# A change to a kernel

A Trainium2 kernel in Tile. Each change is traced through the code before it is run; then its result is given, and at the end why.

## The inputs

From the reference program:

~~~python
D_MODEL = 1024
BATCH = 1
SEQ = 1024
DEPTH = 2
GRID_W = 64
CTX_LEN = 256
HEAD_DIM = 64
ROPE_THETA = 10000.0
NORM_EPS = 1e-6
Q_BLOCK = 128
D_FF = 4 * D_MODEL
N_MOD = 6
MIX_HALF = D_MODEL // 2
GLA_HEADS = 4
GLA_DV = MIX_HALF // GLA_HEADS
GLA_DK = GLA_DV // 2
GLA_RANK = 16
GLA_NORMALIZER = 16.0
GLA_CHUNK = 64
GLA_QK = GLA_HEADS * GLA_DK
GLA_V = GLA_HEADS * GLA_DV
GQA_HEADS = MIX_HALF // HEAD_DIM
GQA_KV_HEADS = 2
HY_CH = MIX_HALF
HY_ORDER = 2
HY_SHORT = 3
HY_BANDS = 16
HY_EMB = 2 * HY_BANDS + 1
HY_FFN = 64
HY_TARGET = 1e-2
HY_FAST_PCT = 0.3
HY_SLOW_PCT = 1.5
HY_COLS = (HY_ORDER + 1) * HY_CH
DIFF_HEADS = MIX_HALF // (2 * HEAD_DIM)
DIFF_QK = DIFF_HEADS * 2 * HEAD_DIM
DIFF_V = DIFF_HEADS * 2 * HEAD_DIM
EVEN_COLS = 2 * GLA_QK + 2 * GLA_V + 2 * GLA_RANK + (GQA_HEADS + 2 * GQA_KV_HEADS) * HEAD_DIM
EVEN_MIX = GLA_V + GQA_HEADS * HEAD_DIM
ODD_COLS = HY_COLS + 2 * DIFF_QK + DIFF_V
ODD_MIX = HY_CH + DIFF_V
~~~

The reference program's inputs, by name, type and shape:

~~~text
x: float32 [1, 1024, 1024]
c: float32 [1, 1024]
ctx: float32 [1, 256, 1024]
c_ctx: float32 [1024]
w_ada: float32 [2, 1024, 6144]
b_ada: float32 [2, 6144]
norm_g: float32 [2, 4, 1024]
w_mlp_in: float32 [2, 1024, 4096]
w_mlp_out: float32 [2, 4096, 1024]
ev_w_in: float32 [1, 1024, 2336]
ev_w_lr: float32 [1, 2, 16, 256]
ev_b_lr: float32 [1, 2, 256]
ev_gla_g: float32 [1, 128]
ev_qk_g: float32 [1, 2, 64]
ev_w_out: float32 [1, 1024, 1024]
od_w_in: float32 [1, 1024, 3072]
od_conv_w: float32 [1, 3, 1536]
od_conv_b: float32 [1, 1536]
od_f_w1: float32 [1, 33, 64]
od_f_b1: float32 [1, 64]
od_f_w2: float32 [1, 64, 64]
od_f_b2: float32 [1, 64]
od_f_w3: float32 [1, 64, 2048]
od_hy_bias: float32 [1, 2, 512]
od_lam: float32 [1, 4, 64]
od_diff_g: float32 [1, 128]
od_w_out: float32 [1, 1024, 1024]
~~~

## The kernel

This version passes the check below. Parts that the changes do not touch are left out, as marked.

~~~python
from contextlib import ExitStack
import math
import concourse.bass as bass
import concourse.tile as tile
from concourse import mybir
from concourse._compat import with_exitstack
F32 = mybir.dt.float32
FR = mybir.dt.float32r
U32 = mybir.dt.uint32
ACTF = mybir.ActivationFunctionType
ALU = mybir.AluOpType
AX = mybir.AxisListType
PSUM = bass.MemoryType.PSUM
DRAM = bass.MemoryType.DRAM
D = 1024
KT = 8
DFF = 4096
NF = DFF // 128
NC_T = 2
NX_T = 8
NT = NC_T + NX_T
# ... lines 22 to 26 left out
def f(ap):
    return ap.bitcast(F32)
def setup(g, stack, tc, ins):
# ... lines 30 to 35 left out
    g.dram = stack.enter_context(tc.tile_pool(name="dscr", bufs=1, space=DRAM))
# ... lines 37 to 59 left out
def banks(g, st, name, **bufs):
    g.ps = st.enter_context(g.tc.tile_pool(name=name, bufs=1, space=PSUM, reuse_waits="tile"))
    g.ps_bufs = bufs
def psa(g, shape, dt=F32, name="pa", tag="tr"):
    return g.ps.tile(shape, dt, name=name, tag=tag, bufs=g.ps_bufs[tag])
def psb(g, name="pb"):
    return psa(g, [128, 1024], name=name, tag="pb")
def split(g, hi, lo, src):
    g.nc.scalar.activation(hi, src, ACTF.Copy)
    g.nc.vector.tensor_tensor(lo, src, f(hi), op=ALU.subtract)
def mm3(g, out, terms):
    nc = g.nc
    n = len(terms)
    for i, (ah, al, bh, bl) in enumerate(terms):
        nc.tensor.matmul(out, ah, bh, start=(i == 0), stop=False)
        nc.tensor.matmul(out, ah, bl, start=False, stop=False)
        nc.tensor.matmul(out, al, bh, start=False, stop=(i == n - 1))
# ... lines 77 to 87 left out
MODS = {2: ("G", 1), 3: ("B", None), 4: ("A", 2), 5: ("G", 3), 0: ("B", None), 1: ("A", 0)}
def pipelined(items):
    live = []
    items = iter(items)
    while True:
        item = next(items, None)
        if item is not None:
            live.append([list(item), ()])
        if not live:
            return
        for it in reversed(live):
# ... lines 99 to 113 stand in the diff
        else:
            nc.vector.tensor_tensor(r[0:n], r[0:n], gr[0:n], op=ALU.mult)
    return r
def w_ada(g, layer, j, kt):
    return g.i["w_ada"][layer, kt * 128:(kt + 1) * 128, j * D:(j + 1) * D]
def ada_first(g, pool):
    nc = g.nc
    out = []
    for j in (1, 0):
        ps = psb(g, "ada_ps")
        for kt in range(KT):
            w = g.wt.tile([128, D], F32, name="w_ada", tag=("whi", "wlo")[kt % 2])
            nc.sync.dma_start(out=w, in_=w_ada(g, 0, j, kt))
# ... lines 127 to 133 stand in the diff
            for h in range(2):
                sl = slice(h * 512, h * 512 + 512)
                nc.tensor.matmul(ps[:, sl], g.sel[:, s, :], r[:, sl], start=True, stop=True)
            o = pool.tile([128, D], F32, name=f"mod{j}{s}")
# ... lines 138 to 146 stand in the diff
            w = pool.tile([128, D], F32, name="w_ada", tag="w_ada", bufs=3)
            nc.sync.dma_start(out=w, in_=w_ada(g, layer, j, kt))
            for s in range(n):
                if kt == 0:
                    nc.vector.tensor_scalar(acc[s], w, g.sc[:, 0, s:s + 1], None, op0=ALU.mult)
                else:
                    nc.vector.scalar_tensor_tensor(acc[s], w, g.sc[:, kt, s:s + 1], acc[s], op0=ALU.mult, op1=ALU.add)
            yield
        ps = psb(g, "ada_ps")
        for s in range(n):
            hi = pool.tile([128, D], FR, name="ada_hi", tag="ada_hi")
            lo = pool.tile([128, D], FR, name="ada_lo", tag="ada_lo")
            nc.scalar.activation(hi, acc[s], ACTF.Copy)
            nc.gpsimd.tensor_tensor(lo, acc[s], f(hi), op=ALU.subtract)
            for h in range(2):
                sl = slice(h * 512, h * 512 + 512)
                for w, x in enumerate((hi, lo)):
                    nc.tensor.matmul(ps[0:n, sl], g.cols[:, s, 0:n], x[:, sl],
                                     start=(s == 0 and w == 0), stop=(s == n - 1 and w == 1))
        r = mod_rows(g, pool, layer, j, ps, n)
        m = g.dram.tile([n, D], F32, name=f"mods{layer}{j}")
        nc.sync.dma_start(out=m, in_=r[0:n])
        g.mods[layer, j] = m
        yield
def mod(g, pool, layer, j, streams, name="mod", **kw):
    out = []
    for s in streams:
        o = pool.tile([128, D], F32, name=name, **kw)
        g.nc.sync.dma_start(out=o, in_=g.mods[layer, j][s:s + 1, :].partition_broadcast(128))
        out.append(o)
    return out
def weave(main, *others):
    due = [0.0] * len(others)
    for _ in main:
        for i, (gen, rate) in enumerate(others):
            due[i] += rate
            while due[i] >= 1.0:
                due[i] -= 1.0
                next(gen, None)
    for gen, _ in others:
        for _ in gen:
            pass
def pre_norm(g, pool, x_t, a, b):
    nc = g.nc
    h = pool.tile([128, D], F32, name="pn_h", tag="tmp", bufs=3)
    ss = g.small.tile([128, 1], F32, name="pn_ss", tag="pn_ss")
    nc.scalar.activation(h, x_t, ACTF.Square, accum_out=ss)
    r = rstd(g, ss, 1, D)
    nc.vector.scalar_tensor_tensor(h, x_t, r, a, op0=ALU.mult, op1=ALU.mult)
    nc.gpsimd.tensor_tensor(h, h, b, op=ALU.add)
    return h
class FeatT:
# ... lines 199 to 205 left out
    def dst(self, t, k0, nk):
        if t < NC_T:
            sl = slice(t * 128, t * 128 + 128)
            return self.c[:, k0:k0 + nk, 0, sl], self.c[:, k0:k0 + nk, 1, sl]
        hi, lo = self.x[(t - NC_T) // 4]
        sl = slice((t - NC_T) % 4 * 128, (t - NC_T) % 4 * 128 + 128)
        return hi[:, k0:k0 + nk, sl], lo[:, k0:k0 + nk, sl]
    def lhs(self, t, kt):
        if t < NC_T:
            sl = slice(t * 128, t * 128 + 128)
            return self.c[:, kt, 0, sl], self.c[:, kt, 1, sl]
        hi, lo = self.x[(t - NC_T) // 4]
        sl = slice((t - NC_T) % 4 * 128, (t - NC_T) % 4 * 128 + 128)
        return hi[:, kt, sl], lo[:, kt, sl]
def to_feat(g, ft, t, src, k0=0, nk=KT):
    nc = g.nc
    for q in range(0, nk, 4):
        ps = psa(g, [128, 4, 128], name="tr_ps")
        for k in range(4):
            nc.tensor.transpose(ps[:, k, :], src[:, (q + k) * 128:(q + k + 1) * 128], g.ident)
        hi, lo = ft.dst(t, k0 + q, 4)
        split(g, hi, lo, ps)
def w_tiles(g, w, pieces, n):
    nc = g.nc
    out = []
    for k2 in range(KT // 2):
        raw = g.raw.tile([128, 2, n], F32, name="w_raw", tag="raw")
        o = 0
        for c0, width in pieces:
            nc.sync.dma_start(
                out=raw[:, :, o:o + width],
                in_=w[k2 * 256:(k2 + 1) * 256, c0:c0 + width].rearrange("(k p) c -> p k c", p=128))
            o += width
        hi = g.wt.tile([128, 2, n], FR, name="w_hi", tag="whi")
        lo = g.wt.tile([128, 2, n], FR, name="w_lo", tag="wlo")
        split(g, hi, lo, raw)
# ... lines 242 to 255 stand in the diff
    c, x = ap
    if t < NC_T:
        return c[t * 128:(t + 1) * 128, :]
    return x[(t - NC_T) * 128:(t - NC_T + 1) * 128, :]
GQA_Q = 1568
GQA_KV = 2080
# ... lines 262 to 267 stand in the diff
    g.p0 = [g.dram.tile([128, GQA_Q], F32, name=f"p0_{t}") for t in range(NT)]
    g.gq = [g.dram.tile([128, 8, 128], F32, name=f"gq_{t}") for t in range(NT)]
    g.gk = g.dram.tile([128, 4, NT * 128], F32, name="gk")
# ... lines 271 to 287 stand in the diff
        nc.sync.dma_start(out=gk, in_=g.i["ev_qk_g"][0, 1:2, :].partition_broadcast(128))
        tabs = rope_tables(g, pr, "tq")
        def head_prep(src, nh, t, gain):
            r = head_rstd(g, pr, src, nh, 64)
            nc.vector.tensor_tensor(src, src, r.unsqueeze(2).to_broadcast([128, nh, 64]), op=ALU.mult)
            nc.gpsimd.tensor_tensor(src, src, gain.unsqueeze(1).to_broadcast([128, nh, 64]), op=ALU.mult)
            if t < NC_T:
                return src
            return rope(g, pr, src, nh, tabs[0][:, t - NC_T, :], tabs[1][:, t - NC_T, :])
        def keep(c0):
# ... lines 298 to 338 stand in the diff
    t2 = pool.tile([128, NX_T, 64], F32, name=f"{name}2")
    nc.sync.dma_start(out=t1, in_=g.i["k_cos"].rearrange("(t p) d -> p t d", p=128))
    nc.sync.dma_start(out=t2, in_=g.i["k_sin"].rearrange("(t p) d -> p t d", p=128))
    return t1, t2
def rope(g, pool, src, nh, t1, t2):
    nc = g.nc
    o = pool.tile([128, nh, 64], F32, name="rp_o", tag=f"rp_o{nh}")
    u = pool.tile([128, nh, 64], F32, name="rp_u", tag=f"rp_u{nh}")
    nc.vector.tensor_tensor(o, src, t1.unsqueeze(1).to_broadcast([128, nh, 64]), op=ALU.mult)
    sv = src.rearrange("p h (i two) -> p h i two", two=2)
    uv = u.rearrange("p h (i two) -> p h i two", two=2)
    tv = t2.rearrange("p (i two) -> p i two", two=2)
    for k in range(2):
        nc.gpsimd.tensor_tensor(uv[:, :, :, k], sv[:, :, :, 1 - k],
                                tv[:, :, k].unsqueeze(1).to_broadcast([128, nh, 32]), op=ALU.mult)
    nc.gpsimd.tensor_tensor(o, o, u, op=ALU.add)
    return o
def head_rstd(g, pool, src, nh, dim):
    nc = g.nc
    sq = pool.tile([128, nh, dim], F32, name="hr_sq", tag=f"hr_sq{nh}")
    nc.scalar.activation(sq, src, ACTF.Square)
# ... lines 360 to 362 left out
def scores(g, q_t, k_w, has_x):
    nc = g.nc
    sc = psa(g, [128, 256], name="s_ctx", tag="sc")
# ... lines 366 to 385 left out
def gqa(g, y_put):
    nc = g.nc
    with ExitStack() as st:
# ... lines 389 to 391 left out
        pr = st.enter_context(g.tc.tile_pool(name="gq_pr", bufs=2))
# ... lines 393 to 396 left out
        kTs = kv.tile([128, 4, NT * 128], FR, name="kT")
        nc.sync.dma_start(out=f(kTs), in_=g.gk)
        kT = [[kTs[:, 2 * h + w, :] for w in range(2)] for h in range(2)]
        v = kv.tile([128, NT, 2, 2, 64], FR, name="gq_v")
        nc.sync.dma_start(out=f(v).rearrange("p t h w d -> p t (h w d)"), in_=g.gv)
        def prep_q(t):
            qT = pr.tile([128, 8, 128], FR, name="qT", tag="qT")
            nc.sync.dma_start(out=f(qT), in_=g.gq[t])
            return qT
# ... lines 406 to 476 left out
def gla(g, st, y_put):
    nc = g.nc
    cs = st.enter_context(g.tc.tile_pool(name="gl_c", bufs=1, reuse_waits="tile"))
    wk = st.enter_context(g.tc.tile_pool(name="gl_w", bufs=2, reuse_waits="tile"))
# ... lines 481 to 504 left out
    slot = [cs.tile([128, 2, 4, 128], F32, name=f"slot{t}") for t in range(NT)]
# ... lines 506 to 511 left out
    def load(t, b):
        p = wk.tile([128, 512], F32, name="gl_qk", tag="gl_qk", bufs=3)
        nc.sync.dma_start(out=p, in_=g.p0[t][:, 0:512])
        lr = wk.tile([128, 32], F32, name="gl_lr", tag="gl_lr")
        nc.sync.dma_start(out=lr, in_=g.p0[t][:, 1536:1568])
        return t, b, p, lr
    def decay(t, b, p, lr):
# ... lines 519 to 521 left out
        gk = psa(g, [128, 512], name="gk_ps", tag="ac")
# ... lines 523 to 527 left out
        nc.vector.scalar_tensor_tensor(la, gk, 0.0, la, op0=ALU.min, op1=ALU.subtract)
        return t, b, p, la
    def weights(t, b, p, la):
# ... lines 531 to 550 left out
    def turn(t, b, eb, ei, ee, qi):
# ... lines 552 to 639 left out
    def norm(t, sg, o):
        r = head_rstd(g, wk, o, 4, 128)
        for h in range(4):
            nc.vector.scalar_tensor_tensor(sg[:, h, :], o[:, h, :], r[:, h:h + 1], sg[:, h, :],
                                           op0=ALU.mult, op1=ALU.mult)
        y_put(t, 0, sg.rearrange("p h e -> p (h e)"))
    nc.vector.memset(slot[0][0:64, 0], 0.0)
    nc.vector.memset(slot[NC_T - 1][64:128, 1], 0.0)
    yield
    order = list(reversed(range(NC_T))) + list(reversed(range(NC_T, NT)))
    yield from pipelined((lambda t=t, n=n: load(t, n % 2), decay, weights, turn, inner, states)
                         for n, t in enumerate(order))
    yield from pipelined((lambda t=t: forward(t), outer, norm) for t in range(NT))
def post_norm(g, parts, x_t, gate, tmp, junk=None):
    junk = tmp if junk is None else junk
# ... lines 655 to 657 left out
    for i, (y, c0) in enumerate(parts):
        w = y.shape[-1]
        nc.scalar.activation(junk[:, c0:c0 + w], y, ACTF.Square, accum_out=ss[:, i:i + 1])
    if n == 2:
        nc.vector.tensor_tensor(ss[:, 2:3], ss[:, 0:1], ss[:, 1:2], op=ALU.add)
    r = rstd(g, ss[:, 2:3] if n == 2 else ss[:, 0:1], 1, D)
    for y, c0 in parts:
        w = y.shape[-1]
        nc.vector.scalar_tensor_tensor(tmp[:, c0:c0 + w], y, r, gate[:, c0:c0 + w], op0=ALU.mult, op1=ALU.mult)
    nc.gpsimd.tensor_tensor(x_t, x_t, tmp, op=ALU.add)
# ... lines 668 to 674 stand in the diff
        half[t] = pool.tile([128, 512], F32, name=f"oph{t}")
        nc.scalar.copy(half[t], ps)
    def second(t, ps):
        x_t = pool.tile([128, D], F32, name="x_in", tag="x_in", bufs=3)
# ... lines 679 to 687 stand in the diff
    w2 = g.i["w_mlp_out"][layer]
    NB = DFF // 256
    acc = {t: pool.tile([128, D], F32, name=f"acc{t}") for t in range(NC_T, NT)}
    cacc = [psb(g, "cacc") for _ in range(NC_T)] if has_ctx else None
    groups = (["c"] if has_ctx else []) + [0, 1]
    wts = {}
    gates = []
    def weights(b):
        up, dn = [], []
        for i in range(2):
            fi = 2 * b + i
            for dst in (up, dn):
                raw = g.raw.tile([128, KT, 128], F32, name="w_raw", tag="raw")
                if dst is up:
                    src = w1[:, fi * 128:(fi + 1) * 128].rearrange("(k p) c -> p k c", p=128)
                else:
                    src = w2[fi * 128:(fi + 1) * 128, :].rearrange("p (k c) -> p k c", c=128)
                nc.sync.dma_start(out=raw, in_=src)
                hi = g.wt.tile([128, KT, 128], FR, name="w_hi", tag="whi")
                lo = g.wt.tile([128, KT, 128], FR, name="w_lo", tag="wlo")
                split(g, hi, lo, raw)
                dst.append((hi, lo))
        wts[b] = up, [tuple(x.rearrange("p k c -> p (k c)") for x in d) for d in dn]
    def up(b, gr, i):
        h1, l1 = wts[b][0][i]
        ps = psa(g, [128, 512], name="up_ps", tag="ac")
# ... lines 714 to 716 left out
        if gr == "c":
            n = 256
            for kt in range(KT):
# ... lines 720 to 734 left out
    def down(b, gr, hid):
        last = b == NB - 1
        for i in range(NC_T if gr == "c" else 4):
# ... lines 738 to 740 left out
            for c in range(2):
                cs = slice(c * 512, c * 512 + 512)
                ps = psa(g, [128, 512], name="dn_ps") if wide is None else wide[:, cs]
                for k, ((hi, lo), (h2, l2)) in enumerate(zip(hid, wts[b][1])):
                    first = k == 0 and (gr != "c" or b == 0)
# ... lines 746 to 755 left out
            if wide is not None and gr != "c":
                if b == 0:
                    nc.scalar.copy(acc[t], wide)
                else:
                    nc.vector.tensor_tensor(acc[t], wide, acc[t], op=ALU.add)
            if last:
                if not gates:
                    gates.extend(mod(g, pool, layer, 5, range(1 + has_ctx), name="gate", tag="gate", bufs=2))
                x_t = g.raw.tile([128, D], F32, name="x_in", tag="raw")
                nc.sync.dma_start(out=x_t, in_=x_rows(x_src, t))
                y = cacc[i] if gr == "c" else acc[t]
                tmp = pool.tile([128, D], F32, name="po_t", tag="ctmp")
                post_norm(g, [(y, 0)], x_t, gates[1 if gr == "c" else 0], tmp if gr == "c" else y, tmp)
                sink(t, x_t)
    steps = [(b, gr) for b in range(NB) for gr in groups]
    weights(0)
    prev = None
    for b, gr in steps:
        if gr == groups[-1] and b + 1 < NB:
            weights(b + 1)
        hid = [up(b, gr, i) for i in range(2)]
        if prev:
            down(*prev)
        prev = (b, gr, hid)
    down(*prev)
class Scratch:
    def __init__(self, g, name):
        self.t = [g.dram.tile([128, D], F32, name=f"{name}_{t}") for t in range(NT)]
def layer0_tail(g, y_of, ft, sink):
    nc = g.nc
# ... lines 786 to 803 stand in the diff
GB = 16
def in_proj1(g, ft, src):
    nc = g.nc
    w = g.i["od_w_in"][0]
    g.dq = g.dram.tile([128, 2, 4, 2, 512], F32, name="dq")
    g.dk = g.dram.tile([128, 8, NT * 128], F32, name="dk")
# ... lines 810 to 865 stand in the diff
            for i in range(4):
                u = cvp.tile([128, 1026], F32, name="hy_u", tag="hy_u", bufs=2)
                nc.gpsimd.memset(u[:, 0:1], 0.0)
                nc.gpsimd.memset(u[:, 1025:1026], 0.0)
                for gr in range(2):
                    ps = psa(g, [128, 512], name="hy_ps", tag="ac")
                    xh, xl = ft.x[gr]
                    mm3(g, ps, [(wt[kt][0][:, i * 128:(i + 1) * 128], wt[kt][1][:, i * 128:(i + 1) * 128],
                                 xh[:, kt, :], xl[:, kt, :]) for kt in range(KT)])
                    nc.scalar.copy(u[:, 1 + gr * 512:513 + gr * 512], ps)
                cv = cvp.tile([128, 1024], F32, name="hy_cv", tag="hy_cv", bufs=5)
# ... lines 877 to 879 left out
                nc.vector.scalar_tensor_tensor(cv, u[:, 2:1026], cw[:, c, 2:3], cv, op0=ALU.mult, op1=ALU.add)
                cvs.append(cv)
            for tt in range(NX_T):
                ps = psa(g, [128, 512], name="cv_ps")
                for i in range(4):
# ... lines 885 to 891 stand in the diff
    two_pi = 2.0 * math.pi
    c1 = 6.28125
    c2 = two_pi - c1
    with g.tc.tile_pool(name="hyh", bufs=1, reuse_waits="tile") as p:
# ... lines 896 to 906 left out
        def sine(dst, ps, b, n):
# ... lines 908 to 917 left out
            g.last_sin = nc.scalar.activation(dst, a, ACTF.Sin)
        h1 = p.tile([64, 1024], F32, name="h1")
        h2 = p.tile([128, 1024], F32, name="h2")
        for s in range(2):
            sl = slice(s * 512, s * 512 + 512)
            ps = psa(g, [128, 512], name="hh_ps")
# ... lines 924 to 935 left out
def split_dram(g, pool, src, n, name):
    d = g.dram.tile([128, n, 2, 128], F32, name=name)
    for b in range(0, n, 4):
        raw = pool.tile([128, 4, 128], F32, name="sd_raw", tag="hy_b", bufs=2)
# ... lines 940 to 944 left out
def const_split(g, pool, src, shape, name):
    raw = pool.tile(shape, F32, name=f"{name}_raw", tag="cs_raw")
# ... lines 947 to 951 left out
class Spectra:
# ... lines 953 to 965 left out
    def first(self, t2, terms):
# ... lines 967 to 972 left out
    def tile(self, name, dt=F32, bufs=2):
        return self.pool.tile([128, HY], dt, name=name, tag=name, bufs=bufs)
    def load(self, gi):
        g, nc = self.g, self.g.nc
        bt = self.tile("hy_b")
        nc.sync.dma_start(out=bt, in_=self.a[gi * 8:gi * 8 + 8].rearrange("k c t x -> k (c t) x"))
        hi, lo = self.tile("hy_bh", FR), self.tile("hy_bl", FR)
        split(g, hi, lo, bt)
        return hi, lo
    def group(self, mat, hl):
        ps = psa(self.g, [128, HY], name="sp_ps", tag="hy")
# ... lines 984 to 989 left out
def hy_filters(g, pool):
# ... lines 991 to 1006 left out
    def taps_first(o):
# ... lines 1008 to 1010 left out
        raw = pool.tile([128, 1024], F32, name="w3_raw", tag="w3_raw")
        for k in range(2):
            nc.sync.dma_start(out=raw[k * 64:(k + 1) * 64, :], in_=g.i["od_f_w3"][0, :, o * 1024:(o + 1) * 1024])
        split(g, w3a, w3b, raw)
        bias = pool.tile([1, HY], F32, name="hy_bias", tag="hy_bias")
        nc.sync.dma_start(out=bias, in_=g.i["od_hy_bias"][0, o:o + 1, :])
        def taps(t2, d):
            ps = psa(g, [128, HY], name="tap_ps", tag="tp")
# ... lines 1019 to 1027 left out
            split(g, hi, lo, h)
# ... lines 1029 to 1035 left out
        def first(t2, hf, hb):
            sp.first(t2, [(sp.f1,) + hf, (f1z if t2 == 0 else f1b,) + hb])
        return pipelined((lambda t2=t2: taps2(t2), first) for t2 in (0, 4, 1, 7, 2, 6, 3, 5))
    def second(o):
        sp = sps[o]
        def load(gi):
            return gi, sp.mat(g.m2, gi), sp.load(gi)
        def keep(gi, mat, hl):
            k = sp.tile("hy_k")
# ... lines 1045 to 1053 stand in the diff
    sp = Spectra(g, pool)
    g1 = const_split(g, pool, g.i["k_g1"], [128, 256], "g1")
    def rows(ap, t2):
        return ap.rearrange("(a b) c -> b a c", b=8)[t2]
    def part(o, gi, half):
        return g.hk[o][gi, half * 64:half * 64 + 64, :].unsqueeze(0).to_broadcast([2, 64, HY])
    def load(o, gi):
        ka, kb = sp.tile("hy_ka"), sp.tile("hy_kb", bufs=1)
        nc.sync.dma_start(out=ka, in_=part(o, gi, 0))
        nc.sync.dma_start(out=kb, in_=part(o, gi, 1))
        if gi == 0:
            nc.sync.dma_start(out=ka[64:65, :], in_=g.hk[o][0, 64:65, :])
            for h in range(2):
                nc.vector.memset(kb[h * 64:h * 64 + 1, :], 0.0)
        return gi, ka, kb, sp.mat(g.m2, gi), sp.mat(g.m2i, gi), sp.load(gi)
    def product(gi, ka, kb, m, mi, hl):
        ps = sp.group(m, hl)
        xs = sp.tile("hy_xs", bufs=1)
        nc.scalar.activation(xs[0:64], ps[64:128], ACTF.Copy, scale=-1.0)
        nc.scalar.activation(xs[64:128], ps[0:64], ACTF.Copy)
        nc.vector.tensor_tensor(ka, ps, ka, op=ALU.mult)
        nc.gpsimd.tensor_tensor(xs, xs, kb, op=ALU.mult)
        nc.gpsimd.tensor_tensor(ka, ka, xs, op=ALU.add)
        yh, yl = sp.tile("hy_yh", FR), sp.tile("hy_yl", FR)
        split(g, yh, yl, ka)
        return gi, mi, (yh, yl)
    def back(gi, mi, hl):
        dt = sp.tile("hy_z")
        nc.scalar.copy(dt, sp.group(mi, hl))
# ... lines 1083 to 1091 left out
    def first(t2, zh, zl):
# ... lines 1093 to 1102 left out
        ps = psa(g, [128, HY], name="y_ps", tag="hy")
        mm3(g, ps, es)
        nc.vector.tensor_tensor(z, ps, z, op=ALU.mult)
        return t2, z
    def keep(t2, z):
        nc.sync.dma_start(out=rows(g.hy, t2), in_=z)
    yield from pipelined((lambda t2=t2: load_z(0, t2), split_z, first) for t2 in range(8))
    for o in range(2):
        yield from pipelined((lambda gi=gi, o=o: load(o, gi), product, back) for gi in range(GB))
        end = (split_z, first) if o == 0 else (keep,)
        yield from pipelined((lambda t2=t2, o=o: load_z(1 + o, t2), split_e, inverse) + end for t2 in range(8))
LAM_INIT = 0.8 - 0.6 * math.exp(-0.3 * 1)
def diff_attn(g, st, y_put):
    nc = g.nc
    tb = st.enter_context(g.tc.tile_pool(name="df_tb", bufs=1, reuse_waits="tile"))
    kv = st.enter_context(g.tc.tile_pool(name="df_kv", bufs=2, reuse_waits="tile"))
    pr = st.enter_context(g.tc.tile_pool(name="df_pr", bufs=1, reuse_waits="tile"))
# ... lines 1120 to 1136 left out
    def load(h):
        k = kv.tile([128, 2, NT * 128], FR, name="dkT", tag="dkT")
        nc.sync.dma_start(out=f(k), in_=g.dk[:, 2 * h:2 * h + 2, :])
        v = kv.tile([128, NT, 2, 128], FR, name="dvT", tag="dvT")
        nc.sync.dma_start(out=f(v).rearrange("p t w e -> p t (w e)"), in_=g.dv[:, h])
        heads[h] = k, v
    def load_q(u):
        h, qg = u
        q = kv.tile([128, 2, 2, 512], FR, name="dqT", tag="dqT")
        for c in range(2):
            src = g.dq[c * 64:c * 64 + 64, qg, h].rearrange("d w t -> d (w t)")
# ... lines 1148 to 1150 left out
    def score(u, i):
        h, qg = u
# ... lines 1153 to 1155 left out
        l, ps, r = state[u]
        p = []
        for c in range(2):
            qs = [qTs[u][:, c, w, i * 128:(i + 1) * 128] for w in range(2)]
            sc, sx = scores(g, qs, (heads[h][0][:, c, :],) * 2, True)
            a = pr.tile([128, NT * 128], F32, name="df_pp", tag="df_pp", bufs=8) if c == 0 else \
                pr.tile([128, NT * 128], F32, name="df_p1", tag="df_p1", bufs=1)
# ... lines 1163 to 1172 left out
        ps = psa(g, [128, 4, 128], name="pt_ps")
# ... lines 1174 to 1192 left out
    def finish(u, o_sb):
        h, qg = u
        r = state.pop(u)[2]
        ps = psa(g, [128, 4, 128], name="ot_ps")
        for i in range(4):
            nc.tensor.transpose(ps[:, i, :], o_sb[:, i * 128:(i + 1) * 128], g.ident)
        o = pr.tile([128, 4, 128], F32, name="df_o", tag="df_o")
        for i in range(4):
            nc.scalar.activation(o[:, i, :], ps[:, i, :], ACTF.Copy, scale=r[:, i, 2:3])
        rr = head_rstd(g, pr, o, 4, 128)
        for i in range(4):
            nc.vector.scalar_tensor_tensor(o[:, i, :], o[:, i, :], rr[:, i:i + 1], gain, op0=ALU.mult, op1=ALU.mult)
            y_put(NC_T + qg * 4 + i, h * 128, o[:, i, :])
    units = [(h, qg) for h in range(4) for qg in range(2)]
    load(0)
    load_q(units[0])
    load_q(units[1])
    for i in range(4):
        score(units[0], i)
        yield
    def ksteps():
        for n, u in enumerate(units):
            h, qg = u
            nxt = units[n + 1] if n + 1 < len(units) else None
            if qg == 0 and h + 1 < 4:
                load(h + 1)
            if n + 2 < len(units):
                load_q(units[n + 2])
            for kt in range(NT):
                if nxt and kt % 2 == 0 and kt < 8:
                    score(nxt, kt // 2)
                yield (lambda u=u, kt=kt: front(u, kt), back) + ((out, finish) if kt == NT - 1 else ())
    yield from pipelined(ksteps())
def layer1_tail(g, y_of, ft, x2, sink):
    nc = g.nc
# ... lines 1228 to 1244 stand in the diff
def tile_kernel(ctx, tc, ins, out):
    g = Ctx()
    setup(g, ctx, tc, ins)
    def dense(n):
# ... lines 1249 to 1255 stand in the diff
        hy_hidden(g)
        in_proj0(g, ftp)
    yd = [g.dram.tile([128, D], F32, name=f"yd_{t}") for t in range(NT)]
    def put(dst, off):
        def go(t, c0, cols):
            tc.nc.sync.dma_start(out=dst[t][:, off + c0:off + c0 + cols.shape[-1]], in_=cols)
        return go
    gqa(g, put(yd, 512))
    with ExitStack() as st:
# ... lines 1265 to 1272 stand in the diff
        ft = FeatT(g, ftp, True)
        layer0_tail(g, lambda t, d: tc.nc.sync.dma_start(out=d, in_=yd[t]), ft,
                    lambda t, x_t: tc.nc.sync.dma_start(out=x2.t[t], in_=x_t))
        in_proj1(g, ft, x2)
    y1d = [g.dram.tile([128, HY], F32, name=f"y1d_{t}") for t in range(NT)]
    with ExitStack() as st:
        banks(g, st, "ps_d", tr=2, o=1, sc=1, pb=1, hy=2)
        conv = hy_conv(g, st.enter_context(tc.tile_pool(name="hcv", bufs=1, reuse_waits="tile")))
        weave(diff_attn(g, st, put(y1d, 0)), (conv, 0.85))
    st, ftp = dense(2)
    def y1_load(t, d):
        tc.nc.sync.dma_start(out=d[:, 0:512], in_=g.hy[(t - NC_T) * 128:(t - NC_T + 1) * 128, :])
        tc.nc.sync.dma_start(out=d[:, 512:1024], in_=y1d[t])
    with st:
        layer1_tail(g, y1_load, FeatT(g, ftp, False), x2,
                    lambda t, x_t: tc.nc.sync.dma_start(out=out[0, (t - NC_T) * 128:(t - NC_T + 1) * 128, :], in_=x_t))
_INS = ["x", "c", "ctx", "c_ctx", "w_ada", "b_ada", "norm_g", "w_mlp_in", "w_mlp_out", "ev_w_in", "ev_w_lr", "ev_b_lr",
        "ev_gla_g", "ev_qk_g", "ev_w_out", "od_w_in", "od_conv_w", "od_conv_b", "od_f_w1", "od_f_b1", "od_f_w2",
        "od_f_b2", "od_f_w3", "od_hy_bias", "od_lam", "od_diff_g", "od_w_out"]
def _consts():
# ... lines 1293 to 1302 left out
    same = (j // 64) == (i // 64)
# ... lines 1304 to 1306 left out
    tt = pos / f4(1023)
# ... lines 1308 to 1345 left out
    kt = 2 * np.pi * np.outer(t1, t1) / 256
# ... lines 1347 to 1366 left out
~~~

## The check

Each version is built for the chip and then run in the instruction-level simulator with its race detector on. The run must end, and the outputs must be finite and agree with the reference within bounds. A version can fail by a data race, a semaphore race, a deadlock, NaN or inf, wrong values, a read of memory that it has not written, or a refusal by the build. The simulator fills memory that was never written with NaN and refuses most reads of bytes that still belong to an earlier tile. Tile gives a tile its slot at its first write; tiles of one tag take their slots in the order in which the code first writes them, while other ready work may be reordered; a deadlock over slots is found when the kernel is built.

## Change 1, to the kernel above

~~~diff
--- before.py
+++ after.py
@@ -99,15 +99,15 @@
             it[1] = it[0].pop(0)(*it[1])
         live = [it for it in live if it[0]]
         yield
-def mod_rows(g, pool, layer, j, ps, n):
+def mod_rows(g, pool, layer, j, ps, n, tag="ada_row"):
     nc = g.nc
     kind, grow = MODS[j]
-    b = pool.tile([2, D], F32, name="ada_b", tag="ada_b")
+    b = pool.tile([2, D], F32, name="ada_b", tag=tag, bufs=3)
     nc.sync.dma_start(out=b[0:n], in_=g.i["b_ada"][layer:layer + 1, j * D:(j + 1) * D].partition_broadcast(n))
-    r = pool.tile([2, D], F32, name="ada_r", tag="ada_r")
+    r = pool.tile([2, D], F32, name="ada_r", tag=tag, bufs=3)
     nc.vector.tensor_tensor(r[0:n], ps[0:n], b[0:n], op=ALU.add)
     if grow is not None:
-        gr = pool.tile([2, D], F32, name="ada_g", tag="ada_g")
+        gr = pool.tile([2, D], F32, name="ada_g", tag=tag, bufs=3)
         nc.sync.dma_start(out=gr[0:n], in_=g.i["norm_g"][layer, grow:grow + 1, :].partition_broadcast(n))
         if kind == "A":
             nc.vector.scalar_tensor_tensor(r[0:n], r[0:n], 1.0, gr[0:n], op0=ALU.add, op1=ALU.mult)
@@ -127,7 +127,7 @@
             for h in range(2):
                 sl = slice(h * 512, h * 512 + 512)
                 nc.tensor.matmul(ps[0:2, sl], g.sc[:, kt, :], w[:, sl], start=(kt == 0), stop=(kt == KT - 1))
-        r = mod_rows(g, pool, 0, j, ps, 2)
+        r = mod_rows(g, pool, 0, j, ps, 2, "tmp")
         out.append([])
         for s in range(2):
             ps = psb(g, "ada_bc")
@@ -138,9 +138,9 @@
             nc.scalar.copy(o, ps)
             out[-1].append(o)
     return out
-def ada_rest(g, pool):
-    nc = g.nc
-    for layer, j in [(0, j) for j in (2, 3, 4, 5)] + [(1, j) for j in range(6)]:
+def ada_rest(g, pool, chunks):
+    nc = g.nc
+    for layer, j in chunks:
         n = 2 if layer == 0 or j < 2 else 1
         acc = [pool.tile([128, D], F32, name="ada_acc", tag="ada_acc", bufs=2) for _ in range(n)]
         for kt in range(KT):
@@ -242,14 +242,24 @@
         for k in range(2):
             out.append((hi[:, k, :], lo[:, k, :]))
     return out
-def proj(g, ft, w, pieces, tiles, dst):
-    n = sum(p[1] for p in pieces)
-    wt = w_tiles(g, w, pieces, n)
-    for t in tiles:
+def proj(g, ft, w, blocks):
+    wts = {}
+    def weights(i):
+        if i < len(blocks):
+            pieces = blocks[i][0]
+            wts[i] = w_tiles(g, w, pieces, sum(p[1] for p in pieces))
+    def product(i, n, t):
         ps = psa(g, [128, 512], name="pj_ps", tag="ac")
-        mm3(g, ps[:, 0:n], [ft.lhs(t, kt) + wt[kt] for kt in range(KT)])
-        dst(t, ps[:, 0:n])
-        yield
+        mm3(g, ps[:, 0:n], [ft.lhs(t, kt) + wts[i][kt] for kt in range(KT)])
+        return t, ps[:, 0:n]
+    weights(0)
+    for i, (pieces, tiles, before, after) in enumerate(blocks):
+        n = sum(p[1] for p in pieces)
+        for k, t in enumerate(tiles):
+            if k == len(tiles) // 2:
+                weights(i + 1)
+            first = (lambda t=t, s=before[0]: s(t),) + before[1:] if before else (lambda t=t: (t,),)
+            yield first[:-1] + (lambda *a, i=i, n=n, s=first[-1]: product(i, n, *s(*a)),) + after
 def x_rows(ap, t):
     if isinstance(ap, Scratch):
         return ap.t[t]
@@ -262,6 +272,16 @@
 def to_heads(g, ps, src, n):
     for i in range(n):
         g.nc.tensor.transpose(ps[:, i, :], src(i), g.identr)
+def norm_stages(g, pool, ft, src, A, B):
+    def norm(t):
+        x_t = pool.tile([128, D], F32, name="x_in", tag="x_in", bufs=3)
+        g.nc.sync.dma_start(out=x_t, in_=x_rows(src, t))
+        s = 1 if t < NC_T else 0
+        return t, pre_norm(g, pool, x_t, A[s], B[s])
+    def turn(t, h):
+        to_feat(g, ft, t, h)
+        return t,
+    return norm, turn, lambda t: (t,)
 def in_proj0(g, ftp):
     nc = g.nc
     src = (g.i["ctx"][0], g.i["x"][0])
@@ -271,17 +291,9 @@
     g.gv = g.dram.tile([128, NT, 256], F32, name="gv")
     w = g.i["ev_w_in"][0]
     ft = FeatT(g, ftp, True)
-    with g.tc.tile_pool(name="ip0", bufs=1, reuse_waits="tile") as p0:
-        A, B = ada_first(g, p0)
-        for t in range(NT):
-            x_t = p0.tile([128, D], F32, name="x_in", tag="x_in", bufs=4)
-            nc.sync.dma_start(out=x_t, in_=x_rows(src, t))
-            s = 1 if t < NC_T else 0
-            to_feat(g, ft, t, pre_norm(g, p0, x_t, A[s], B[s]))
     with ExitStack() as st:
         stg = st.enter_context(g.tc.tile_pool(name="ip_stg", bufs=3, reuse_waits="tile"))
         pr = st.enter_context(g.tc.tile_pool(name="ip_pr", bufs=1, reuse_waits="tile"))
-        bg = st.enter_context(g.tc.tile_pool(name="ip_bg", bufs=1, reuse_waits="tile"))
         gq = pr.tile([128, 64], F32, name="gq_gq")
         gk = pr.tile([128, 64], F32, name="gq_gk")
         nc.sync.dma_start(out=gq, in_=g.i["ev_qk_g"][0, 0:1, :].partition_broadcast(128))
@@ -298,41 +310,49 @@
             def go(t, ps):
                 st = stg.tile([128, 512], F32, name="stg", tag="stg")
                 nc.scalar.copy(st, ps)
-                nc.sync.dma_start(out=g.p0[t][:, c0:c0 + 512], in_=st)
-            return go
-        def keep_kv(t, ps):
+                nc.scalar.dma_start(out=g.p0[t][:, c0:c0 + 512], in_=st)
+            return go,
+        def prep_kv(t, ps):
             st = stg.tile([128, 288], F32, name="stg", tag="stg")
             nc.scalar.copy(st, ps)
-            nc.sync.dma_start(out=g.p0[t][:, 1536:1568], in_=st[:, 0:32])
+            nc.scalar.dma_start(out=g.p0[t][:, 1536:1568], in_=st[:, 0:32])
+            vs = pr.tile([128, 2, 2, 64], FR, name="v_st", tag="v_st")
+            split(g, vs[:, :, 0, :], vs[:, :, 1, :], st[:, 160:288].rearrange("p (h d) -> p h d", d=64))
+            nc.sync.dma_start(out=g.gv[:, t, :], in_=f(vs).rearrange("p h w d -> p (h w d)"))
             o = head_prep(st[:, 32:160].rearrange("p (h d) -> p h d", d=64), 2, t, gk)
-            ks = pr.tile([128, 2, 2, 2, 64], FR, name="k_st", tag="x_st")
+            ks = pr.tile([128, 2, 2, 2, 64], FR, name="k_st", tag="x_st", bufs=2)
             for h in range(2):
                 split(g, ks[:, h, 0], ks[:, h, 1], o[:, h:h + 1, :].to_broadcast([128, 2, 64]))
+            return t, ks
+        def turn_kv(t, ks):
             ps = psa(g, [128, 4, 128], FR, name="kt_ps")
             to_heads(g, ps, lambda i: ks[:, i // 2, i % 2].rearrange("p a d -> p (a d)"), 4)
             kT = pr.tile([128, 4, 128], FR, name="kT", tag="x_T")
-            nc.vector.tensor_copy(kT, ps)
-            nc.sync.dma_start(out=g.gk[:, :, t * 128:(t + 1) * 128], in_=f(kT))
-            vs = pr.tile([128, 2, 2, 64], FR, name="v_st", tag="v_st")
-            split(g, vs[:, :, 0, :], vs[:, :, 1, :], st[:, 160:288].rearrange("p (h d) -> p h d", d=64))
-            nc.sync.dma_start(out=g.gv[:, t, :], in_=f(vs).rearrange("p h w d -> p (h w d)"))
-        def keep_q(t, ps):
+            nc.scalar.copy(kT, ps)
+            nc.scalar.dma_start(out=g.gk[:, :, t * 128:(t + 1) * 128], in_=f(kT))
+        def prep_q(t, ps):
             st = stg.tile([128, 512], F32, name="stg", tag="stg")
             nc.scalar.copy(st, ps)
             o = head_prep(st.rearrange("p (h d) -> p h d", d=64), 8, t, gq)
-            qs = pr.tile([128, 8, 2, 64], FR, name="q_st", tag="x_st")
+            qs = pr.tile([128, 8, 2, 64], FR, name="q_st", tag="x_st", bufs=2)
             split(g, qs[:, :, 0, :], qs[:, :, 1, :], o)
+            return t, qs
+        def turn_q(t, qs):
             qT = pr.tile([128, 8, 128], FR, name="qT", tag="x_T")
             for q in range(2):
                 ps = psa(g, [128, 4, 128], FR, name="qt_ps")
                 to_heads(g, ps, lambda i: qs[:, q * 4 + i].rearrange("p a d -> p (a d)"), 4)
-                (nc.scalar.copy if q else nc.vector.tensor_copy)(qT[:, q * 4:q * 4 + 4, :], ps)
-            nc.sync.dma_start(out=g.gq[t], in_=f(qT))
-        def main():
-            for pieces, dst in (([(1536, 32), (GQA_KV, 256)], keep_kv), ([(GQA_Q, 512)], keep_q),
-                                ([(0, 512)], keep(0)), ([(512, 512)], keep(512)), ([(1024, 512)], keep(1024))):
-                yield from proj(g, ft, w, pieces, range(NT), dst)
-        weave(main(), (ada_rest(g, bg), 2.0))
+                nc.scalar.copy(qT[:, q * 4:q * 4 + 4, :], ps)
+            nc.scalar.dma_start(out=g.gq[t], in_=f(qT))
+        every = range(NT)
+        with g.tc.tile_pool(name="ip0", bufs=1, reuse_waits="tile") as p0:
+            A, B = ada_first(g, p0)
+            items = proj(g, ft, w, [([(1536, 32), (GQA_KV, 256)], every, norm_stages(g, p0, ft, src, A, B), (prep_kv, turn_kv)),
+                                    ([(GQA_Q, 512)], every, (), (prep_q, turn_q))]
+                         + [([(c, 512)], every, (), keep(c)) for c in (0, 512, 1024)])
+            run(pipelined(next(items) for _ in every))
+        bg = st.enter_context(g.tc.tile_pool(name="ip_bg", bufs=1, reuse_waits="tile"))
+        weave(pipelined(items), (ada_rest(g, bg, [(0, j) for j in (2, 3, 4, 5)]), 0.9))
 def rope_tables(g, pool, name):
     nc = g.nc
     t1 = pool.tile([128, NX_T, 64], F32, name=f"{name}1")
@@ -668,7 +688,16 @@
 def run(gen):
     for _ in gen:
         pass
-def out_proj(g, w, ft, tiles, pool, x_src, gates, sink):
+def y_stages(g, pool, ft, y_of):
+    def load(t):
+        y = pool.tile([128, D], F32, name="y_in", tag="tmp", bufs=3)
+        y_of(t, y)
+        return t, y
+    def turn(t, y):
+        to_feat(g, ft, t, y)
+        return t,
+    return load, turn, lambda t: (t,)
+def out_proj(g, w, ft, tiles, pool, load, x_src, gates, sink):
     nc = g.nc
     half = {}
     def first(t, ps):
@@ -679,9 +708,8 @@
         nc.sync.dma_start(out=x_t, in_=x_rows(x_src, t))
         tmp = pool.tile([128, D], F32, name="po_t", tag="tmp", bufs=3)
         post_norm(g, [(half[t], 0), (ps, 512)], x_t, gates[1 if t < NC_T else 0], tmp)
-        sink(t, x_t)
-    run(proj(g, ft, w, [(0, 512)], tiles, first))
-    run(proj(g, ft, w, [(512, 512)], tiles, second))
+        return t, x_t
+    run(pipelined(proj(g, ft, w, [([(0, 512)], tiles, load, (first,)), ([(512, 512)], tiles, (), (second,) + sink)])))
 def mlp(g, layer, ft, has_ctx, pool, x_src, sink):
     nc = g.nc
     w1 = g.i["w_mlp_in"][layer]
@@ -786,18 +814,15 @@
     x1 = Scratch(g, "x1")
     src = (g.i["ctx"][0], g.i["x"][0])
     with g.tc.tile_pool(name="op", bufs=1, reuse_waits="tile") as pool:
-        for t in range(NT):
-            x_t = pool.tile([128, D], F32, name="y_in", tag="tmp", bufs=3)
-            y_of(t, x_t)
-            to_feat(g, ft, t, x_t)
         gates = mod(g, pool, 0, 2, (0, 1), "gate", tag="gate", bufs=2)
         A = mod(g, pool, 0, 4, (0, 1), "modA", tag="modA", bufs=2)
         B = mod(g, pool, 0, 3, (0, 1), "modB", tag="modB", bufs=2)
         def mid(t, x_t):
             s = 1 if t < NC_T else 0
             nc.sync.dma_start(out=x1.t[t], in_=x_t)
-            to_feat(g, ft, t, pre_norm(g, pool, x_t, A[s], B[s]))
-        out_proj(g, g.i["ev_w_out"][0], ft, range(NT), pool, src, gates, mid)
+            return t, pre_norm(g, pool, x_t, A[s], B[s])
+        out_proj(g, g.i["ev_w_out"][0], ft, range(NT), pool, y_stages(g, pool, ft, y_of), src, gates,
+                 (mid, lambda t, h: to_feat(g, ft, t, h)))
     with g.tc.tile_pool(name="mlp", bufs=1, reuse_waits="tile") as pool:
         mlp(g, 0, ft, True, pool, x1, sink)
 HY = 512
@@ -810,56 +835,57 @@
     g.dv = g.dram.tile([128, 4, NT, 256], F32, name="dv")
     g.hv = [g.dram.tile([1024, HY], F32, name=f"hv{j}") for j in range(3)]
     with ExitStack() as st:
-        pool = st.enter_context(g.tc.tile_pool(name="ip1", bufs=1, reuse_waits="tile"))
-        A = mod(g, pool, 1, 1, (0, 1), "modA", tag="modA", bufs=2)
-        B = mod(g, pool, 1, 0, (0, 1), "modB", tag="modB", bufs=2)
-        for t in range(NT):
-            x_t = pool.tile([128, D], F32, name="x_in", tag="x_in", bufs=4)
-            nc.sync.dma_start(out=x_t, in_=x_rows(src, t))
-            s = 1 if t < NC_T else 0
-            to_feat(g, ft, t, pre_norm(g, pool, x_t, A[s], B[s]))
-    with ExitStack() as st:
         stg = st.enter_context(g.tc.tile_pool(name="ip_stg", bufs=3, reuse_waits="tile"))
+        with g.tc.tile_pool(name="ip_pr1", bufs=1, reuse_waits="tile") as pr:
+            tabs = rope_tables(g, pr, "tx")
+            def roped(t, ps):
+                s = stg.tile([128, 8, 64], F32, name="stg", tag="stg")
+                nc.scalar.copy(s.rearrange("p h d -> p (h d)"), ps)
+                if t < NC_T:
+                    return s
+                return rope(g, pr, s, 8, tabs[0][:, t - NC_T, :], tabs[1][:, t - NC_T, :])
+            def prep_q(t, ps):
+                o = roped(t, ps)
+                qs = pr.tile([128, 2, 8, 64], FR, name="dq_s", tag="x_st", bufs=2)
+                split(g, qs[:, 0], qs[:, 1], o)
+                return t, qs
+            def turn_q(t, qs):
+                qT = pr.tile([128, 4, 2, 128], FR, name="dq_T", tag="dq_T")
+                for w in range(2):
+                    ps = psa(g, [128, 4, 128], FR, name="dq_ps")
+                    to_heads(g, ps, lambda i: qs[:, w, 2 * i:2 * i + 2, :].rearrange("p a d -> p (a d)"), 4)
+                    nc.scalar.copy(qT[:, :, w, :], ps)
+                qg, t0 = (t - NC_T) // 4, (t - NC_T) % 4 * 128
+                nc.scalar.dma_start(out=g.dq[:, qg, :, :, t0:t0 + 128].rearrange("p h w t -> p (h w) t"),
+                                    in_=f(qT).rearrange("p h w t -> p (h w) t"))
+            def prep_k(t, ps):
+                o = roped(t, ps)
+                ks = pr.tile([128, 8, 2, 64], FR, name="dk_s", tag="x_st", bufs=2)
+                split(g, ks[:, :, 0, :], ks[:, :, 1, :], o)
+                return t, ks
+            def turn_k(t, ks):
+                kT = pr.tile([128, 8, 128], FR, name="dk_T", tag="dq_T")
+                for q in range(2):
+                    ps = psa(g, [128, 4, 128], FR, name="dk_ps")
+                    to_heads(g, ps, lambda i: ks[:, q * 4 + i].rearrange("p a d -> p (a d)"), 4)
+                    nc.scalar.copy(kT[:, q * 4:q * 4 + 4, :], ps)
+                nc.scalar.dma_start(out=g.dk[:, :, t * 128:(t + 1) * 128], in_=f(kT))
+            def keep_v(t, ps):
+                vs = pr.tile([128, 4, 2, 128], FR, name="dv_s", tag="dv_s")
+                split(g, vs[:, :, 0, :], vs[:, :, 1, :], ps.rearrange("p (h e) -> p h e", h=4))
+                nc.sync.dma_start(out=g.dv[:, :, t, :], in_=f(vs).rearrange("p h w e -> p h (w e)"))
+            with g.tc.tile_pool(name="ip1", bufs=1, reuse_waits="tile") as pool:
+                A = mod(g, pool, 1, 1, (0, 1), "modA", tag="modA", bufs=2)
+                B = mod(g, pool, 1, 0, (0, 1), "modB", tag="modB", bufs=2)
+                items = proj(g, ft, w, [([(2048, 512)], range(NT), norm_stages(g, pool, ft, src, A, B), (prep_k, turn_k)),
+                                        ([(2560, 512)], range(NT), (), (keep_v,)),
+                                        ([(1536, 512)], range(NC_T, NT), (), (prep_q, turn_q))])
+                run(pipelined(items))
         cvp = st.enter_context(g.tc.tile_pool(name="ip_cv", bufs=1, reuse_waits="tile"))
         cw = cvp.tile([128, 12, 4], F32, name="cw")
         for j in range(3):
             nc.sync.dma_start(out=cw[:, :, j], in_=g.i["od_conv_w"][0, j].rearrange("(k p) -> p k", p=128))
         nc.sync.dma_start(out=cw[:, :, 3], in_=g.i["od_conv_b"][0].rearrange("(k p) -> p k", p=128))
-        tabs = rope_tables(g, cvp, "tx")
-        def roped(t, ps):
-            s = stg.tile([128, 8, 64], F32, name="stg", tag="stg")
-            nc.scalar.copy(s.rearrange("p h d -> p (h d)"), ps)
-            if t < NC_T:
-                return s
-            return rope(g, cvp, s, 8, tabs[0][:, t - NC_T, :], tabs[1][:, t - NC_T, :])
-        def keep_q(t, ps):
-            o = roped(t, ps)
-            qs = cvp.tile([128, 2, 8, 64], FR, name="dq_s", tag="x_st", bufs=2)
-            split(g, qs[:, 0], qs[:, 1], o)
-            qT = cvp.tile([128, 4, 2, 128], FR, name="dq_T", tag="dq_T")
-            for w in range(2):
-                ps = psa(g, [128, 4, 128], FR, name="dq_ps")
-                to_heads(g, ps, lambda i: qs[:, w, 2 * i:2 * i + 2, :].rearrange("p a d -> p (a d)"), 4)
-                (nc.scalar.copy if w else nc.vector.tensor_copy)(qT[:, :, w, :], ps)
-            qg, t0 = (t - NC_T) // 4, (t - NC_T) % 4 * 128
-            nc.sync.dma_start(out=g.dq[:, qg, :, :, t0:t0 + 128].rearrange("p h w t -> p (h w) t"),
-                              in_=f(qT).rearrange("p h w t -> p (h w) t"))
-        def keep_k(t, ps):
-            o = roped(t, ps)
-            ks = cvp.tile([128, 8, 2, 64], FR, name="dk_s", tag="x_st", bufs=2)
-            split(g, ks[:, :, 0, :], ks[:, :, 1, :], o)
-            kT = cvp.tile([128, 8, 128], FR, name="dk_T", tag="dk_T")
-            for q in range(2):
-                ps = psa(g, [128, 4, 128], FR, name="dk_ps")
-                to_heads(g, ps, lambda i: ks[:, q * 4 + i].rearrange("p a d -> p (a d)"), 4)
-                (nc.scalar.copy if q else nc.vector.tensor_copy)(kT[:, q * 4:q * 4 + 4, :], ps)
-            nc.sync.dma_start(out=g.dk[:, :, t * 128:(t + 1) * 128], in_=f(kT))
-        def keep_v(t, ps):
-            vs = cvp.tile([128, 4, 2, 128], FR, name="dv_s", tag="dv_s")
-            split(g, vs[:, :, 0, :], vs[:, :, 1, :], ps.rearrange("p (h e) -> p h e", h=4))
-            nc.sync.dma_start(out=g.dv[:, :, t, :], in_=f(vs).rearrange("p h w e -> p h (w e)"))
-        for j, dst in enumerate((keep_q, keep_k, keep_v)):
-            run(proj(g, ft, w, [(1536 + j * 512, 512)], range(NC_T if j == 0 else 0, NT), dst))
         for j in range(3):
             wt = w_tiles(g, w, [(j * 512, 512)], 512)
             cvs = []
@@ -885,7 +911,7 @@
                     nc.tensor.transpose(ps[:, i * 128:(i + 1) * 128], cvs[i][:, tt * 128:(tt + 1) * 128], g.ident)
                 s = stg.tile([128, 512], F32, name="stg", tag="stg")
                 nc.scalar.copy(s, ps)
-                nc.sync.dma_start(out=g.hv[j][tt * 128:(tt + 1) * 128, :], in_=s)
+                nc.scalar.dma_start(out=g.hv[j][tt * 128:(tt + 1) * 128, :], in_=s)
 def hy_hidden(g):
     nc = g.nc
     g.hid_d = g.dram.tile([128, 1024], F32, name="hid_d")
@@ -1045,9 +1071,14 @@
             nc.scalar.copy(k, sp.group(mat, hl))
             nc.scalar.dma_start(out=g.hk[o][gi], in_=k)
         return pipelined((lambda gi=gi: load(gi), keep) for gi in range(GB))
-    run(taps_first(0))
-    weave(second(0), (taps_first(1), 0.5))
-    run(second(1))
+    yield from taps_first(0)
+    one = taps_first(1)
+    for n, _ in enumerate(second(0)):
+        if n % 2:
+            next(one, None)
+        yield
+    yield from one
+    yield from second(1)
 def hy_conv(g, pool):
     nc = g.nc
     g.hy = g.dram.tile([1024, HY], F32, name="hy")
@@ -1228,17 +1259,14 @@
     x3 = Scratch(g, "x3")
     tiles = range(NC_T, NT)
     with g.tc.tile_pool(name="op1", bufs=1, reuse_waits="tile") as pool:
-        for t in tiles:
-            x_t = pool.tile([128, D], F32, name="y_in", tag="tmp", bufs=3)
-            y_of(t, x_t)
-            to_feat(g, ft, t, x_t)
         gates = mod(g, pool, 1, 2, (0,), "gate")
         A = mod(g, pool, 1, 4, (0,), "modA")
         B = mod(g, pool, 1, 3, (0,), "modB")
         def mid(t, x_t):
             nc.sync.dma_start(out=x3.t[t], in_=x_t)
-            to_feat(g, ft, t, pre_norm(g, pool, x_t, A[0], B[0]))
-        out_proj(g, g.i["od_w_out"][0], ft, tiles, pool, x2, gates, mid)
+            return t, pre_norm(g, pool, x_t, A[0], B[0])
+        out_proj(g, g.i["od_w_out"][0], ft, tiles, pool, y_stages(g, pool, ft, y_of), x2, gates,
+                 (mid, lambda t, h: to_feat(g, ft, t, h)))
     with g.tc.tile_pool(name="mlp1", bufs=1, reuse_waits="tile") as pool:
         mlp(g, 1, ft, False, pool, x3, sink)
 @with_exitstack
@@ -1249,7 +1277,7 @@
         st = ExitStack()
         banks(g, st, f"ps_d{n}", tr=2, ac=2, pb=2)
         g.wt = st.enter_context(tc.tile_pool(name=f"wt{n}", bufs=5, reuse_waits="tile"))
-        g.raw = st.enter_context(tc.tile_pool(name=f"raw{n}", bufs=3, reuse_waits="tile"))
+        g.raw = st.enter_context(tc.tile_pool(name=f"raw{n}", bufs=2 if n == 0 else 3, reuse_waits="tile"))
         return st, st.enter_context(tc.tile_pool(name=f"ft{n}", bufs=1, reuse_waits="tile"))
     st, ftp = dense(0)
     with st:
@@ -1265,8 +1293,10 @@
         banks(g, st, "ps_gl", tr=2, ac=2, pb=2)
         run(gla(g, st, put(yd, 0)))
     with ExitStack() as st:
-        banks(g, st, "ps_hf", tp=3, hy=5)
-        hy_filters(g, st.enter_context(tc.tile_pool(name="hf", bufs=1, reuse_waits="tile")))
+        banks(g, st, "ps_hf", tp=2, hy=4, pb=1)
+        bg = st.enter_context(tc.tile_pool(name="bg1", bufs=1, reuse_waits="tile"))
+        weave(hy_filters(g, st.enter_context(tc.tile_pool(name="hf", bufs=1, reuse_waits="tile"))),
+              (ada_rest(g, bg, [(1, j) for j in range(6)]), 1.2))
     x2 = Scratch(g, "x2")
     st, ftp = dense(1)
     with st:
~~~

### Trace

1. Hunks in the diff's order.
 - `mod_rows`: three [2, D] rows share one tag with `bufs=3`. `ada_first` passes "tmp".
 - `ada_rest`: takes `chunks`.
 - `proj`: becomes a generator of stage tuples over several blocks. The weights of block i+1 are requested half way through block i (tags "whi", "wlo"). PSUM tag "ac".
 - `norm_stages`, `in_proj0`: norm, turn, product, prep, turn stages. "x_st" goes to 2, and p0 is nested before `bg`.
 - `y_stages`, `out_proj`, `layer0_tail`, `layer1_tail`: load, turn, product, `first`, then product, `second`, `mid`, turn, in one `pipelined`.
 - `in_proj1`: three blocks in one `pipelined`; pools ip_pr1 and ip1.
 - `hy_filters`: a generator woven with `ada_rest` in pool bg1. Banks tp=2, hy=4, pb=1.
 - `dense`: raw has 2 buffers for n == 0.

2. `mod_rows`. Are three slots of one tag enough? One call writes `b`, `r` and at most `gr`, which is three. After a call that writes all three, the next call's `b` can reuse the first slot, whose reader is the earlier add. In `ada_first`, `r` is read by the `g.sel` matmuls before later "tmp" tiles need its slot. Three slots suffice.

3. `proj` calls. With `before` of three functions, `first[:-1]` holds two stages and the third is merged with `product`, so the product is an item's third stage. With `before` empty, the product is its first stage. `turn` returns `t,` and `product` returns `(t, ps)`, which match the next stages' arguments. `i`, `n` and `s` are bound as defaults, so late binding does no harm.

4. SBUF in `in_proj0`. `raw` loses 4096 bytes and "x_st" gains 4096. The pool p0 holds mods 16384, x_in 12288 and tmp 12288, which is 40960. The pool `bg` holds acc 8192, w_ada 12288, hi and lo 8192, rows 12288, also 40960. The weave phase therefore totals what it did before. For `in_proj1`: wt 40 KiB, raw 12, ft 80 if its tiles follow the shapes used, stg 6, ip_pr1 24, ip1 40, or 202 KiB. The setup pools are left out, so the comparison with 208 KiB cannot be closed.

5. PSUM in `ps_hf`. "tp" and "hy" tiles of [128, 512] fp32 fill one bank each: 2 + 4. "pb" of [128, 1024] fills two. The total is 8, and the Trainium skill's page on PSUM gives 8 banks of 2 KiB per partition. It fits.

6. `in_proj0` in motion. `run(pipelined(next(items) for _ in every))` takes ten items, all of block 0, and drains them. `weights(1)` at k = 5 finds one free "whi" slot (5 minus 4). The other three wait for block 0's products. Can that lock? No block 1 product is issued until the drain ends, so ps tiles of block 0 alone pass through "ac", and the weights are released. Later blocks have no `before`, so products stay in item order across the boundary. For item 20 against item 19, product(19) is at tick 19 and product(20) at tick 20 (block-numbered). This part closes.

7. `out_proj` in `layer0_tail`, tiles = 10, block 0 with three `before` functions, block 1 with `()`. Does the product order still follow the blocks here? `live.append` adds one item per tick, and `for it in reversed(live)` runs the newest first.
 - Item 7: load tick 7, turn 8, product 9, `first` 10.
 - Item 8: product tick 10, `first` 11.
 - Item 9: product tick 11, `first` 12.
 - Item 10 (block 1, t = 0): product tick 10, `second` 11.
 - Item 11 (block 1, t = 1): product tick 11.
 The code order of first writes to "ac" is ps7 (tick 9), ps10, ps8 (tick 10), ps11, ps9 (tick 11). Block 1 products thus overtake block 0's last two.

8. The weights at that point. `w_tiles` makes four "whi" and four "wlo" tiles per block, since `range(KT // 2)` is 4. `g.wt` has `bufs=5`. Block 0 holds four slots, and `weights(1)` at k = 5 gets one slot for k2 = 0. Its k2 = 1 tile needs a block 0 tile to be released, and every block 0 tile is read by product(9), because each product runs `for kt in range(KT)` over all of `wts[i]`.

9. The PSUM slots, with `banks(... ac=2 ...)` in `dense`.
 - ps10 takes a slot. Its matmuls for kt = 0 and 1 run, then kt = 2 waits for block 1's k2 = 1 tile.
 - ps8 takes the other slot after `first` has copied ps7. Product(8) has block 0's weights, so it ends, and `nc.scalar.copy(half[t], ps)` frees ps8.
 - ps11 is next in tag order. It takes the freed slot and also stops at kt = 2.
 - ps9 now needs a slot. ps10 and ps11 hold both.
 Could ps9 be moved ahead of ps11? Tiles of one tag are first written in the order of the code, so no. Could ps10 be freed? `second` reads ps10 only after its full sum, which needs k2 = 1, 2 and 3 of block 1. Those wait for product(9), which waits for ps9's slot. The cycle is closed: ps9 → ps10/ps11 → block 1's weights → block 0's weights → product(9) → ps9.

10. Does any freedom of the scheduler break it? Moving other ready work does not help, because nothing outside the ring frees a "whi" or an "ac" slot. "ac" has no other users in this phase, and the fifth "whi" slot is the only spare. Even if ps11's first write is delayed, ps9 must come after it.

11. Remaining places. `in_proj1` has the same form: a first block with `norm_stages`, a second with `()`, ten tiles each, and the same `run(pipelined(items))`, so it locks likewise. `layer1_tail` with 8 tiles has it too: items 8 and 9 overtake item 7. In `out_proj` the "tmp" slots are enough, since po_t and two pn_h tiles are three. In `hy_filters` the order `if n % 2` matches the former rate 0.5. The `to_feat` writes in block 1 come after both products of that t.

12. Weighing. The "ac"/"whi" cycle in `out_proj` holds on every schedule that keeps tag order, and it is found while the kernel is built. The space total of `in_proj1` is open; it could refuse the build but nothing printed shows it. The forecast is a slot deadlock, first met in `layer0_tail`'s output projection.

Verdict before the run: it deadlocks (chance of passing: 6 in 100).

### Result

The version deadlocked.

~~~text
DeadlockException: Deadlock detected!
Tile w_hi_9359 (needed by I-9361, InstActivation from kernel.py::68) is waiting for a slot of tag 'whi' of pool 'wt1' (bufs=5); all of that tag's slots are held by w_hi_9184, w_hi_9190, w_hi_9196, w_hi_9202, w_hi_9353.
Tile x_in_9876 (needed by I-9877, InstDMACopy from kernel.py::708) is waiting for a slot of tag 'x_in' (without tag= or offset=, a tile's tag is its name) of pool 'op' (bufs=3); all of that tag's slots are held by x_in_9681, x_in_9750, x_in_9807.
Tile w_raw_10364 (needed by I-10365, InstDMACopy from kernel.py::733) is waiting for a slot of tag 'raw' of pool 'raw1' (bufs=3); all of that tag's slots are held by w_raw_9357, w_raw_9363, w_raw_9369.
Tile pj_ps_9698 (needed by I-9699, InstMatmult from kernel.py::74) is waiting for a slot of tag 'ac' of pool 'ps_d1' (bufs=2); all of that tag's slots are held by pj_ps_9590, pj_ps_9656.
If the tiles on a line above must be live at the same time, raise bufs= for their tag or give some of them another tag.
  line 1393, in kernel: with tile.TileContext(nc) as tc:
~~~

## Trying a fix

Steps 7 to 9 found it: w_hi_9359 is block 1's second weight tile, w_hi_9184 to w_hi_9202 are block 0's four, pj_ps_9698 is ps9, and pj_ps_9590 and pj_ps_9656 are ps10 and ps11. Products must keep item order; padding in `proj` covers `in_proj1` and `layer1_tail` too.

~~~diff
--- before.py
+++ after.py
@@ -259,5 +259,5 @@
             if k == len(tiles) // 2:
                 weights(i + 1)
-            first = (lambda t=t, s=before[0]: s(t),) + before[1:] if before else (lambda t=t: (t,),)
+            first = (lambda t=t, s=before[0]: s(t),) + before[1:] if before else (lambda t=t: (t,),) + (lambda t: (t,),) * 2
             yield first[:-1] + (lambda *a, i=i, n=n, s=first[-1]: product(i, n, *s(*a)),) + after
 def x_rows(ap, t):
~~~

Every product becomes its item's third stage, so item 9 multiplies at tick 11 and item 10 at tick 12. ps9 then precedes ps10 in "ac", product(9) ends and block 0's weights are released. The empty stages take no slot, and in `out_proj` "tmp" and "x_in" need at most three. What remains open is a fault hidden behind this one. Chance of passing: 85 in 100.

The patched version passed the check.

The run confirms the cycle's cure: the kernel builds, ends and agrees with the reference, though the patched version was not run on a chip. The empty stages cure the fault and keep the early request `weights(i + 1)`. What they give up is two ticks between an item's start and its product in blocks without `before`. The fixed `* 2` fits only a three-stage `before`. `in_proj1` and `layer1_tail` passed under the same line, not tried alone.

## Why change 1 failed

The deciding rule, that tiles of one tag are first written in code order, is the check's. `pipelined` keeps item order at a given stage only while no item reaches that stage after fewer stages than the item before it, and `proj` put blocks of depth one behind a block of depth three. Before the change each block was its own `proj` run: every product of one block was coded before `w_tiles` was called for the next.

On a chip. The build stops while the instructions are being ordered, so no program exists and nothing reaches a chip.

The trace in hindsight. The trace's forecast was right: steps 7 to 9 decided it. The message's pools confirm the place: `ps_d1` and `wt1` belong to the dense phase that `layer0_tail` shares with `in_proj1`, and `op` is opened in `layer0_tail` alone. Step 11 holds for `layer1_tail`: item 7's product is at tick 9, item 8's at tick 8, and item 9's at tick 9, coded earlier there because newer items run first. The space total that step 4 left open for `in_proj1` is settled by the pass of the patched version, since the patch touches no pool.

To carry over. When blocks with different numbers of stages before a shared product enter one software pipeline, list the products in code order across the block boundary and check that the later block's products cannot hold all the PSUM slots of their tag ahead of the earlier block's last product while their weights wait for that block's slots.
